# A change to a kernel

A Trainium2 kernel in raw Bass. Each change is traced through the code before it is run; then its result is given, and at the end why.

## The inputs

From the reference program:

~~~python
D_MODEL = 1024
BATCH = 1
SEQ = 1024
DEPTH = 1
D_MIX = D_MODEL
ATT_HEADS = 8
ATT_KV_HEADS = 2
ATT_HEAD_DIM = D_MIX // 16
ATT_WIDTH = ATT_HEADS * ATT_HEAD_DIM
ATT_KV_WIDTH = ATT_KV_HEADS * ATT_HEAD_DIM
WINDOW = 128
MLSTM_HEADS = 4
MLSTM_WIDTH = D_MIX - ATT_WIDTH
MLSTM_HEAD_DIM = MLSTM_WIDTH // MLSTM_HEADS
MLSTM_CHUNK = 64
QK_CONV_WIDTH = 4
IN_COLS = ATT_WIDTH + 2 * ATT_KV_WIDTH + 4 * MLSTM_WIDTH + 2 * MLSTM_HEADS
X_HEADS = 4
X_HEAD_DIM = D_MODEL // X_HEADS
MEM_LEN = 256
D_FF = 2816
FFN_CONV_WIDTH = 3
RMS_EPS = 1e-6
NEG_BIG = -1e30
CHUNK = 64
HEAD_DIM = 64
D_RWKV = 512
D_ATT = 512
D_MIX_2 = D_RWKV + D_ATT
N_RWKV_HEADS = D_RWKV // HEAD_DIM
N_ATT_HEADS = D_ATT // HEAD_DIM
LORA_W = 64
LORA_A = 64
N_LEFT_CHUNKS = 8
BAND = (N_LEFT_CHUNKS + 1) * CHUNK
REL_CLIP = 128
N_REL = CHUNK + REL_CLIP
GN_EPS = 64e-5
D_SHIFT = 4 * D_RWKV + LORA_W + LORA_A
D_IN = D_SHIFT + 4 * D_ATT
_drawn_inputs = setup_inputs
def setup_inputs(seed=0):
    out = dict(first_inputs(seed))
    for name, value in second_inputs(seed + 1).items():
        if name != "x":
            out[name + "_2"] = value
    return out
def setup_inputs(seed=0):
    import zlib
    import numpy as np
    out = dict(_drawn_inputs(seed))
    spreads = {}
    factors = {'norm_mix_g': 6.933,
     'conv_qk_b': 41.621,
     'attn_sinks': 38.528,
     'norm_xattn_g': 8.0,
     'norm_mem_g': 8.0,
     'norm_ffn_g': 3.826,
     'conv_ffn_b': 5.488,
     'norm_final_g': 2.873,
     'b_ada_2': 4.604,
     'w2_2': 5.276,
     'k_k_2': 200.0,
     'k_a_2': 17.404,
     'lnx_g_2': 12.647,
     'lnx_b_2': 64.0,
     'q_norm_g_2': 22.724,
     'k_norm_g_2': 22.964,
     'rel_bias_2': 30.922}
    for name, (base, spread) in spreads.items():
        noise = np.random.default_rng([zlib.crc32(name.encode()), seed]).standard_normal(out[name].shape)
        drawn = base * np.exp(spread * noise) if base else spread * noise
        out[name] = jnp.asarray(drawn.astype(out[name].dtype))
    for name, factor in factors.items():
        out[name] = (out[name] * factor).astype(out[name].dtype)
    return out
~~~

## The kernel

This version passes the check below. Parts that the changes do not touch are left out, as marked.

~~~python
from contextlib import ExitStack
import concourse.bass as bass
from concourse import mybir
F32 = mybir.dt.float32
F32R = mybir.dt.float32r
TOTAL = 52736
ALU = mybir.AluOpType
ACT = mybir.ActivationFunctionType
AX = mybir.AxisListType
MUL, ADD, SUB, MAX, MIN = ALU.mult, ALU.add, ALU.subtract, ALU.max, ALU.min
EH = 0.6065306597126334
SC = 0.25 * 128.0 ** -0.5
NSLOT = 4
COLS = {}
ROWS = {}
CST = {}
def _lay(table, names):
    at = 0
# ... lines 19 to 22 left out
NCOLS = _lay(COLS, [("g_mix", 8), ("g_x", 8), ("g_mem", 8), ("g_ffn", 8), ("g_fin", 8), ("g_n2", 8), ("c", 8),
                    ("b_ada", 24), ("convw", 32), ("convb", 8), ("fw", 66), ("fb", 22), ("mu", 17), ("w0", 4),
                    ("a0", 4), ("kk", 4), ("ka", 4), ("rk", 4), ("qng", 1), ("kng", 1), ("bg", 1), ("gmin", 1), ("gexp", 1)])
NROWS = _lay(ROWS, [("sinks", 8), ("lng", 512), ("lnb", 512)])
NCST = _lay(CST, [("I", 128), ("ones", 128), ("bo", 2), ("mst", 128), ("selh", 512), ("selp", 512)])
NSMALL = 800 + -(NCOLS + NROWS + NCST) % 16
X0 = NCOLS + NROWS + NCST + 32 + NSMALL
PIECES = [X0, 8192, 2048 * NSLOT, 16384, (TOTAL - X0 - 32768) // 16 * 16]
G0 = X0 + 8192
W0 = G0 + NSLOT * 2048
WN = sum(PIECES[3:])
# ... lines 34 to 40 left out
    def on(self, name, *event, by=1):
        self.n[name] = self.n.get(name, 0) + by
        assert self.value.setdefault((name, *event), self.n[name]) == self.n[name], (name, event)
        return self.sem(name), by
    def also(self, name, *event):
        assert self.value.setdefault((name, *event), self.n[name]) == self.n[name], (name, event)
    def at(self, name, *event):
        assert not self.strict or (name, *event) in self.value, (name, event)
        return self.sem(name), self.value.get((name, *event), 1)
# ... lines 50 to 69 left out
    def wait_ge(self, sem, value):
        if self.seen.get(id(sem), 0) < value:
            self.seen[id(sem)] = value
            self.eng.wait_ge(sem, value)
# ... lines 74 to 100 left out
class Memory:
    def __init__(self, nc, ctx, d):
        self.SB, self.SR, self.d = [], [], d
        for i, n in enumerate(PIECES):
            with nc.sbuf_tensor(f"SB{i}", [128, n], F32) as t:
                self.SB.append(t)
            self.SR.append(ctx.enter_context(nc.sbuf_tensor(f"SR{i}", [128, n], F32R)))
# ... lines 108 to 111 left out
        at = 0
        self.fixed = {}
        for name, n in (("cols", NCOLS), ("rows", NROWS), ("cst", NCST), ("mod", 24), ("gs2", 8), ("small", NSMALL)):
            self.fixed[name] = self.SB[0][:, at:at + n]
            at += n
        assert at == X0
        self.mod, self.gs2, self.small = (self.fixed[n] for n in ("mod", "gs2", "small"))
        self.I = self.cs("I")
# ... lines 120 to 129 left out
    def f32(self, a, n):
        return self.seen(self.SB, a, n)
    def f32r(self, a, n):
        return self.seen(self.SR, a, n)
    def work(self, a, n):
        return self.f32(W0 + a, n)
    def col(self, name, i=0, n=1):
        o = COLS[name][0] + i
        return self.fixed["cols"][:, o:o + n]
    def row(self, name, a=0, b=None):
        o, w = ROWS[name]
        return self.fixed["rows"][:, o + a:o + (w if b is None else b)]
# ... lines 142 to 147 stand in the diff
        return self.PS[:, 512 * b:512 * b + 512]
    def parts(self, a, b, n=512):
        hi, lo = ([self.f32r(o + k * n, n) for k in range(8)] for o in (a, b))
        fhi, flo = ([self.f32(o + k * n, n) for k in range(8)] for o in (a, b))
        return hi, lo, fhi, flo, self.f32(a, 8 * n)
# ... lines 153 to 161 left out
    def first(self):
        work, f32, small = self.work, self.f32, self.small
        self.xh = [[f32(X0 + 4096 * h + 512 * k, 512) for k in range(8)] for h in range(2)]
# ... lines 165 to 172 left out
        self.tmp = work(31784, 512)
        self.gate8 = [work(a, 512)[0:8, :] for a in (32296, 7168)]
        self.glog = work(7680, 512)[0:8, :]
        self.c32 = [small[:, a:a + 32] for a in (24, 56, 88, 544, 576, 608, 640, 672)]
        self.arow = small[:, 728:792]
# ... lines 178 to 183 stand in the diff
        self.dec = small[:, 384:416]
        self.XA = [self.akT, work(13312, 1024)]
        self.Cb = [v3(work(31784, 903), 7), v3(work(6144, 903), 7)]
        self.hbuf = [work(0, 1024), work(1024, 1024)]
# ... lines 188 to 192 left out
        self.HA0, self.HX = self.parts(W0 + 4096, W0), self.parts(X0, X0 + 4096)
# ... lines 194 to 202 left out
    def second(self):
        work, f32, small = self.work, self.f32, self.small
        part = lambda a, b: [tiles(v3(x, 4)) for x in (work(a, 2048), b)]
        self.rr4 = [v3(work(16384, 2048), 4), v3(f32(X0, 2048), 4)]
        self.rr = [tiles(x) for x in self.rr4]
        self.kk, self.vv, self.aa = (part(a, work(a, 2048)) for a in (18432, 20480, 24576))
        self.sg = part(22528, f32(X0 + 2048, 2048))
        self.kn, self.rot = part(26624, work(8192, 2048)), part(28672, work(10240, 2048))
        self.yaT = v3(work(0, 4096), 4)
        self.atts = [[f32(G0 + 2048 * u + 1024 * i, 1024) for i in range(2)] for u in (0, 1)]
        self.av = [f32(G0 + 2048 * u + 1024 * i, 1024) for u in (2, 3) for i in range(2)]
        self.BTs = [work(4096, 1280), work(5376, 1280)]
# ... lines 215 to 221 stand in the diff
        self.lo, self.hsq = work(31746, 512), work(32258, 512)
        self.mun = small[:, 512:529]
        self.PLc, self.bon = v3(small[:, 544:608], 4), v3(small[:, 608:672], 8)
        m2 = self.m2
# ... lines 226 to 236 left out
        hs = lambda h: slice(512 * h, 512 * h + 512)
        self.sets = [[self.rot[0]], [self.rot[1], [self.lo, self.hsq, self.pads_s[0][:, 0:512], self.pads_s[1][:, 0:512]]]]
        self.src2 = [self.rr[h] + [self.yaT[:, j, hs(h)] for j in range(4)] for h in range(2)]
        self.OP2 = [self.parts(W0 + 8192, W0 + 12288)[0:2], self.parts(W0 + 26624, W0 + 22528)[0:2]]
        self.back = [tiles(v3(f32(X0 + 4096, 4096), 8)), tiles(v3(work(4096, 4096), 8))]
class Job:
    def __init__(self, name, w, c0, cn, count, src, ready, step, drain, N=512, K=8, cut=8, rows=128, dst=None,
                 view=None, func=ACT.Copy, scale=1.0, wait=(), half=0, base=0):
# ... lines 245 to 253 left out
        self.src, self.ready, self.gain, self.st, self.T, self.before = src, ready, gain, st, T, before
        self.hi, self.lo, self.sq, self.to, self.squares = parts
# ... lines 256 to 259 left out
    def __init__(self, src, ready, free, col, dst, at, l2=False, late=()):
        self.src, self.ready, self.free, self.col, self.at = src, ready, list(free), col, at
# ... lines 262 to 264 left out
def tables(m):
# ... lines 266 to 268 left out
    hs = lambda h: slice(512 * h, 512 * h + 512)
    UP = lambda e, name: [("upto", e, name)]
    for h in range(2):
# ... lines 272 to 306 left out
        for name, c0, count, dst, base in (("lo", 2048, 1, [[m.lo], [m.lo]], 16), ("r", 0, 4, m.rr, 0), ("k", 512, 4, m.kk, 4),
# ... lines 308 to 394 left out
def work(step):
# ... lines 396 to 418 left out
            "win_s": [("pe", 0.9), ("v", 2.0)], "win_x": [("a", 3.0)], "win_p": [("v", 1.6)],
            "win_t": [("pe", 0.9), ("a", 0.6), ("v", 0.5)], "win_o": [("pe", 0.9), ("a", 0.4)]}[name]]
    if name[:6] == "cross_":
        return {"cross_s": [("pe", 3.5), ("v", 1.6)], "cross_x": [("a", 2.0)], "cross_p": [("v", 1.6)],
                "cross_t": [("pe", 0.9), ("a", 0.6), ("v", 0.3)], "cross_o": [("pe", 3.6), ("a", 1.1), ("v", 1.25)]}[name]
# ... lines 424 to 436 stand in the diff
        "ada_mm": [("pe", 1.0), ("v", 0.2)], "ada_t": [("pe", 0.1), ("v", 0.1)], "ev_gate": [("v", 0.7)], "ev_scaled": [("v", 0.75), ("a", 0.3)], "ev_conv_m": [("a", 0.6), ("v", 2.9)],
        "conv_t": [("a", 0.65)], "conv_o": [("v", 0.7)],
        "ev_add": [("v", 0.7)], "ev_out": [("v", 0.75)], "rms_sq": [("a", 5.0)], "rms_add": [("v", 1.25)],
# ... lines 440 to 447 stand in the diff
        "pre_t0": [("v", 0.7)], "pre_up": [("pe", 0.95), ("v", 0.84)], "pre_add": [("pe", 0.95), ("v", 0.84)],
        "pre_turn": [("pe", 0.95), ("v", 0.84)], "seq_x": [("pe", 2.7), ("v", 0.7)], "seq_u": [("pe", 0.93), ("a", 0.6)],
        "seq_z": [("pe", 1.5), ("v", 1.7)], "seq_mean": [("v", 2.2)], "seq_sq": [("a", 0.65)], "seq_var": [("v", 0.85), ("a", 1.5)],
        "seq_norm": [("v", 0.9)], "seq_gain": [("g", 6.3)], "seq_out": [("pe", 0.44), ("v", 0.7)],
# ... lines 452 to 454 left out
class Order:
# ... lines 456 to 482 left out
    def flow(self, main, *sides):
        sides = [[self.busy["pe"], i, g, False] for i, g in enumerate(sides)]
        live = sides + ([[0.0, len(sides), main, True]] if main else [])
        while live:
# ... lines 487 to 501 left out
            for step in steps:
# ... lines 503 to 505 left out
                chained = step[0][:3] == "ev_" or step[0] == "hs_sum"
# ... lines 507 to 666 left out
    def gates(self):
# ... lines 668 to 672 left out
        yield [("gates_scan", b)]
        yield [("gates_max",)]
        yield [("gates_exp",)]
# ... lines 676 to 678 left out
        yield [("gates_t", b, free)]
        self.done.add("gates")
    def mlstm(self, *heads):
        for h in heads:
            yield from self.after("att", "gates")
            for first, second, e, f in (("ml_e", "ml_q", ("ml.v", "e", h), ("ml.v", "dec", h)),
                                        ("ml_s", "ml_k", ("ml.v", "sc", h), ("ml.a", "kt", h))):
                for name, event in ((first, e), (second, f)):
# ... lines 687 to 690 left out
                    if name == "ml_e":
                        yield [("ml_x", h)]
# ... lines 693 to 742 left out
    def cross(self, n):
        if n:
            yield from self.after(("cs", n - 1))
        yield from self.after("kv", f"q{n // 4}")
        yield from self.room((self.pairs, 1), (self.P, 1))
        self.done.add(("cs", n))
# ... lines 749 to 814 left out
    def head_norm(self, tag, places):
# ... lines 816 to 820 left out
        for j in range(n):
            yield [("hs_sum", tag, j, b, bfree), *[("hs_sq", tag, j + 1)] * (j < n - 1 and not s.l2)]
        places.give(b, ("hs.v", "mean", tag) if not s.l2 else ("hs.a", "root", tag))
        yield [("hs_fin", tag, b)]
        yield from self.room((places, 1))
        b, free = places.take()
        places.give(b, ("hs.v", "rr", tag))
        yield [("hs_t", tag, b, free)]
        for j in range(n):
# ... lines 830 to 832 left out
            yield [("hs_o", tag, j, b, free)]
        self.done.add(tag)
        return []
    def norm_qk(self, h, j):
# ... lines 837 to 840 left out
        before = f"qk{h}{j - 1}" if j else "qk03" if h else "kk0"
# ... lines 842 to 899 left out
    def lora(self, half, places):
        yield [("lora_t", half)]
        for j in range(4):
            yield from self.room((places, 2))
            got = []
            for q in range(2):
                got.append(places.take())
                places.give(got[q][0], ("lora.a", "s", half, q, j))
            yield [("lora", half, j, got)]
            self.done.add(("lora", half, j))
    def prepare(self, half, places):
# ... lines 911 to 913 left out
        for j in range(4 + ahead):
            if j < 4:
                yield from self.after(("lora", half, j), *["v1"] * (half and j % 2))
# ... lines 917 to 1002 left out
    def rotated(self, half):
# ... lines 1004 to 1017 left out
        if half:
            for i in range(2):
                self.P.give(3 + i, ("hs.pe", "o", "kk1", 3), ("lora.pe", 1, 3), ("prep.v", "9", 1, 3))
                self.PT.give(2 + i, ("hs.pe", "o", "kk1", 3), ("prep.v", "9", 1, 3), ("prep.g", "c", 1, 3), ("prep.pe", 1, 3))
    def lora_of(self, half):
        if half:
            yield from self.after("lo1", "clear", ("read", 3))
        else:
            yield from self.after("consts", "lo0")
        yield from self.lora(half, self.eight)
    def clear(self):
# ... lines 1029 to 1032 left out
        self.done.add("clear")
# ... lines 1034 to 1053 left out
    def compose(self):
# ... lines 1055 to 1087 left out
        self.flow(chain(T("down1"), self.flagged("end1", ("mark", "down1"), ("mun",)), self.after("n20"), T("lo0"), T("k0"), T("r0"),
                        T("v0"), T("g0"), self.projs(0)),
                  chain(self.last_norms(0), self.flagged("spill0", ("spill", 0))), self.rotated(0), self.lora_of(0), chain(self.after("kk0"), self.norms_qk(0)))
# ... lines 1091 to 1094 left out
        self.flow(chain(self.projs(1), T("g1"), T("lo1"), self.clear(), T("r1"), self.after(("read", 3)), T("k1"), T("v1"), self.gemmN("av12"), self.opens()),
# ... lines 1096 to 1108 left out
def tensor_program(pe, w, m, S, o):
    on, at, bank, pair, cs = S.on, S.at, m.bank, m.pair, m.cs
# ... lines 1111 to 1148 left out
    def sums(tag, out):
        n = o.norms[tag]
        w.wait_ge(*at("cst", 0))
        w.wait_ge(*at("rms.v", "add", tag, 2))
        for t in range(n.T // 128):
            i = pe.matmul(out[:, t:t + 1], n.sq[0][:, 128 * t:128 * t + 128], cs("ones")[:, 0:1], start=True, stop=True)
        i.then_inc(*on("rms.pe", "sum", tag))
# ... lines 1156 to 1159 left out
    def rms_row(tag, b, free):
# ... lines 1161 to 1164 left out
        pe.matmul(pair(b)[:, 0:n.T], cs("ones"), n.sq[1], start=True, stop=True).then_inc(*on("rms.pe", "row", tag))
# ... lines 1166 to 1170 left out
    def last_row(h, b, free):
        for e in S.each(free):
            w.wait_ge(*e)
        for i, tag in enumerate((f"fin{h}", f"n2{h}")):
            w.wait_ge(*at("rms.v", "diag", tag))
            pe.matmul(pair(b)[:, 512 * i:512 * i + 512], cs("ones"), o.norms[tag].sq[1], start=True, stop=True).then_inc(
# ... lines 1177 to 1244 left out
    def gates_f(b, free):
        w.wait_ge(*at("gates.v", "lf", 1))
        w.wait_ge(*at("cst", 0))
# ... lines 1248 to 1252 left out
    def gates_t(b, free):
        iR, fR, bR, mR, c1, wi = m.R
        for e in S.each(free):
            w.wait_ge(*e)
        for q, (src, ready) in enumerate(((c1, ("gates.v", "c1")), (iR, ("gates.a", "ws")), (fR, ("gates.a", "em")))):
            w.wait_ge(*at(*ready))
            for t in range(8):
                c = q * 32 + t * 4
# ... lines 1261 to 1280 stand in the diff
            for n in range(2):
                w.wait_ge(*at("conv.v", "o", f"mqk{n}", t))
        for e in S.each(free):
            w.wait_ge(*e)
# ... lines 1285 to 1367 left out
    def hs_sum(tag, j, b, free):
# ... lines 1369 to 1373 left out
        for t in range(4):
            c = t * 2 * n + 2 * j
            i = pe.matmul(bank(b)[:, c:c + 2], sq[:, t * 128:(t + 1) * 128], cs("bo"), start=True, stop=True)
        i.then_inc(*on("hs.pe", "sum", tag, j))
    def hs_t(tag, b, free):
# ... lines 1379 to 1384 left out
            c = s.at + t * n
            i = transpose(bank(b)[0:n, t * 128:(t + 1) * 128], m.small[:, c:c + n])
        i.then_inc(*on("hs.pe", "t", tag))
    def hs_o(tag, j, b, free):
        n = 2 * len(o.heads[tag].src)
# ... lines 1390 to 1396 stand in the diff
        k0 = (n + 1) * 128 - W
        q_, k_ = m.atts[j % 2]
        w.wait_ge(*at(f"bl{j % 2}", j))
        for _, free in banks:
            for e in S.each(free):
# ... lines 1402 to 1428 left out
    def lora(half, j, got):
        w.wait_ge(*at("lw", 0))
        w.wait_ge(*at("lora.a", "tanh", half))
        for q in range(2):
            for e in S.each(got[q][1]):
                w.wait_ge(*e)
            i = pe.matmul(bank(got[q][0]), m.lw[64 * q:64 * q + 64, 128 * j:128 * j + 128],
                          m.lo[64 * q:64 * q + 64, :], start=True, stop=True)
        i.then_inc(*on("lora.pe", half, j))
    def prep_m(half, j, b, free):
# ... lines 1439 to 1441 left out
        for t in range(4):
            c = t * 8 + 2 * j
            i = pe.matmul(bank(b)[:, c:c + 2], m.sets[half][j % len(m.sets[half])][3][:, t * 128:(t + 1) * 128], cs("bo"), start=True, stop=True)
# ... lines 1445 to 1486 left out
    def pre_ar(cp, got):
        products(cp, got, [(m.aa[cp // 4], x[cp // 4]) for x in (m.sg, m.rr)]).then_inc(*on("pre.pe", "ar", cp))
    def pre_mm(cp, got):
        products(cp, got, [(m.sg[cp // 4], m.aa[cp // 4])]).then_inc(*on("pre.pe", "mm", cp))
    def pre_kn(cp, got):
        products(cp, got, [(m.kk[cp // 4], x[cp // 4]) for x in (m.sg, m.rr)]).then_inc(*on("pre.pe", "kn", cp))
# ... lines 1493 to 1511 left out
    def seq_x(cp, par, b, free, yb, yfree, zb, zfree):
# ... lines 1513 to 1523 left out
        for j in range(4):
            pe.matmul(by_head(yb, j), m.rr[cp // 4][j][:, sl], m.Zb[:, j, :], start=(j == 0), stop=False,
# ... lines 1526 to 1569 left out
    do = dict(mark=lambda name: S.mark("pe", name), mm=mm, mmN=mmN, rms_sum=rms_sum, rms_row=rms_row, last_sum=last_sum,
              last_row=last_row, ada_mm=ada_mm, ada_t=ada_t, av_t=av_t, win_s=win_s,
              win_t=win_t, win_o=win_o, gates_f=gates_f, gates_t=gates_t, ml_e=ml_e, ml_q=ml_q, ml_s=ml_s, ml_k=ml_k,
              ml_v=ml_v, ml_n=ml_n, ml_o=ml_o, cross_s=cross_s, cross_t=cross_t, cross_o=cross_o, hs_sum=hs_sum, hs_t=hs_t,
              hs_o=hs_o, band_s=band_s, band_t=band_t, band_o=band_o, lora=lora, prep_m=prep_m, pre_x=pre_x,
# ... lines 1575 to 1580 left out
def vector_program(v, w, m, S, o):
    on, at, bank, pair, small = S.on, S.at, m.bank, m.pair, m.small
    split = [0]
    def slab(q):
        limit = min(q + 3, o.wall if q < o.wall else len(o.slabs))
        while split[0] < limit:
# ... lines 1587 to 1589 left out
            if parts:
                a = G0 + 2048 * (p % NSLOT)
                w.wait_ge(*at("split.a", p))
                v.tensor_tensor(m.f32r(a, kn * cn), m.f32(a, kn * cn), m.f32r(a + 1024, kn * cn).bitcast(F32),
                                SUB).then_inc(*on("split.v", p))
    def raw(k):
        hi, lo, _, to, _ = m.RAW
        def low(i):
            w.wait_ge(*at("raw.a", "hi", i))
            v.tensor_tensor(lo[i], to[i], hi[i].bitcast(F32), SUB).then_inc(*on("raw.v", "lo", i))
        w.wait_ge(*at("cols", 0))
# ... lines 1601 to 1611 left out
    def ev_gate(j, t, b, q):
        w.wait_ge(*at("gemm.pe", q))
        w.wait_ge(*at("cols", 0))
# ... lines 1615 to 1627 left out
    def conv(j, t, c, K, pads, weight, bias, tail):
# ... lines 1629 to 1637 left out
        w.wait_ge(*at("cols", 0))
# ... lines 1639 to 1655 left out
    def ev_up(j, t, b, q):
# ... lines 1657 to 1661 left out
        v.tensor_tensor(m.glo[t], g, m.ghi[t].bitcast(F32), SUB).then_inc(*on("ffn.v", "lo", j.half, t))
# ... lines 1663 to 1703 left out
    def rms_sum(tag, b, free):
        n = o.norms[tag]
        w.wait_ge(*at("rms.pe", "sum", tag))
# ... lines 1707 to 1715 left out
    def rms_out(tag, k, b):
        n = o.norms[tag]
        def low(i):
            w.wait_ge(*at("rms.a", "hi", tag, i))
            v.tensor_tensor(n.lo[i], n.to[i], n.hi[i].bitcast(F32), SUB).then_inc(*on("rms.v", "lo", tag, i))
        w.wait_ge(*at("cols", 0))
# ... lines 1722 to 1730 left out
    def last_sum(h, b, free):
        f, n = o.norms[f"fin{h}"], o.norms[f"n2{h}"]
        q, q2 = f.st[:, 0:4], f.st[:, 4:8]
        w.wait_ge(*at("rms.pe", "sum", f"n2{h}"))
# ... lines 1735 to 1747 left out
    def last_out(h, k, b):
        f, n = o.norms[f"fin{h}"], o.norms[f"n2{h}"]
        def low(i):
            w.wait_ge(*at("rms.a", "hi", f"n2{h}", i))
            v.scalar_tensor_tensor(out=n.lo[i], in0=n.to[i], scalar=m.mod[:, i:i + 1], in1=n.hi[i].bitcast(F32), op0=ADD,
                                   op1=SUB).then_inc(*on("rms.v", "lo", f"n2{h}", i))
        w.wait_ge(*at("cols", 0))
# ... lines 1755 to 1772 left out
    def ada_t(n, b, free):
        ps, t = half(n % 2), n // 2 * 4
        w.wait_ge(*at("ada.pe", "t", n))
        w.wait_ge(*at("cols", 0))
# ... lines 1777 to 1821 left out
    def gates_log(h):
        w.wait_ge(*at("gates.a", "ln", h))
        v.scalar_tensor_tensor(out=m.gate8[h], in0=m.gate8[h], scalar=m.col("gmin")[0:8, :], in1=m.glog, op0=MIN, op1=SUB).then_inc(
            *on("gates.v", "lf", h))
    def gates_scan(b):
        iR, _, bR, mR, c1, wi = m.R
# ... lines 1828 to 1832 left out
        v.tensor_tensor_scan(bR, wi, f, 0.0, MUL, ADD).then_inc(*on("gates.v", "b"))
        w.wait_ge(*at("gates.a", "i", 1))
        v.tensor_tensor_scan(mR, f, iR, 0.0, ADD, MAX).then_inc(*on("gates.v", "m"))
    def gates_max():
        iR, fR, bR, mR, c1, wi = m.R
# ... lines 1838 to 1840 left out
        v.tensor_tensor(c1, iR, bR, SUB).then_inc(*on("gates.v", "c1"))
        v.tensor_tensor(bR, bR, mR, SUB).then_inc(*on("gates.v", "R1"))
    def gates_exp():
        iR, fR, R1, mR, c1, wi = m.R
        w.wait_ge(*at("gates.v", "R1"))
        v.tensor_tensor(h8(wi), h8(R1), m.M9[:, 0:8].unsqueeze(2).to_broadcast([4, 8, 128]), ADD).then_inc(
# ... lines 1847 to 1856 stand in the diff
    def ml_e(h, b, free):
        E = m.XA[h % 2]
        w.wait_ge(*at("ml.pe", "e", h))
        w.wait_ge(*at("gates.v", "mc"))
        mlstm_free(h)
        for c in range(8):
            i = v.scalar_tensor_tensor(out=E[:, c * 128:(c + 1) * 128], in0=pair(b)[:, c * 128:(c + 1) * 128],
                                       scalar=m.mc[:, 0, c, h:h + 1], in1=m.cs("mst"), op0=ADD, op1=ADD)
        i.then_inc(*on("ml.v", "e", h))
    def ml_q(h, b, free):
# ... lines 1867 to 1915 left out
    def mix_part(h, k):
        hi, lo = m.MX[h][0:2]
        w.wait_ge(*at("mix.a", "hi", h, k))
        v.tensor_tensor(lo[k], m.mixs[k][:, 512 * h:512 * h + 512], hi[k].bitcast(F32), SUB).then_inc(*on("mix.v", "lo", h, k))
# ... lines 1920 to 1938 left out
    def cross_o(n, b, free, q):
        w.wait_ge(*at("cross.a", "hi", n))
        v.tensor_tensor(crossed(1, n), h8(pair(b)), crossed(0, n).bitcast(F32), SUB).then_inc(*on("cross.v", "lo", n))
    def hs_fin(tag, b):
# ... lines 1943 to 1949 left out
        else:
            w.wait_ge(*at("hs.pe", "sum", tag, len(s.src) - 1))
            v.tensor_scalar(st, bank(b)[:, 0:n], 1.0 / 64, 1e-6, MUL, ADD).then_inc(*on("hs.v", "mean", tag))
            w.wait_ge(*at("hs.a", "root", tag))
        v.reciprocal(st, st).then_inc(*on("hs.v", "rcp", tag))
    def hs_t(tag, b, free):
        s = o.heads[tag]
        n = 2 * len(s.src)
# ... lines 1958 to 1964 stand in the diff
        w.wait_ge(*at("cols", 0))
        for e in S.each([*s.ready(j), *s.late]):
            w.wait_ge(*e)
        v.scalar_tensor_tensor(out=s.dst[j], in0=s.src[j], scalar=s.col(j), in1=bank(b), op0=MUL,
                               op1=MUL).then_inc(*on("hs.v", "o", tag, j))
# ... lines 1970 to 1995 left out
    def mun():
        w.wait_ge(*at("cols", 0))
        v.tensor_scalar(m.mun, m.col("mu", 0, 17), -1.0, 1.0, MUL, ADD).then_inc(*on("shift.v", "mun"))
        v.tensor_scalar(m.col("qng"), m.col("qng"), 0.125, None, MUL).then_inc(*on("shift.v", "qng"))
    def prep_a(half, j):
        sets = m.sets[half]
        A, B, C, D = sets[j % len(sets)]
        aa, kk, sg, rr = m.aa[half][j], m.kk[half][j], m.sg[half][j], m.rr[half][j]
        w.wait_ge(*at("lora.a", "s", half, 1, j))
        w.wait_ge(*at("cols", 0))
        for e in S.each(rotation_free(half)):
            w.wait_ge(*e)
        if j % len(sets):
            for e in (("lora.pe", 1, 3), ("hs.pe", "sum", "qk13", 1), ("shift.v", "o", "v1", 3)):
# ... lines 2010 to 2014 left out
        v.tensor_scalar(A, aa, 1.0, m.col("ka", j), SUB, MUL).then_inc(*on("prep.v", "1a", half, j))
# ... lines 2016 to 2018 left out
        w.wait_ge(*at("lora.a", "s", half, 0, j))
        w.wait_ge(*at("rs64", 0))
        v.tensor_tensor_scan(B, m.rs64, sg, 0.0, MUL, ADD).then_inc(*on("prep.v", "4", half, j))
        w.wait_ge(*at("prep.v", "4", half, j))
        v.tensor_tensor(A, B, sg, SUB).then_inc(*on("prep.v", "5", half, j))
        w.wait_ge(*at("prep.v", "1", half, j))
        w.wait_ge(*at("shift.v", "o", f"r{half}", j))
        v.scalar_tensor_tensor(out=D, in0=rr, scalar=m.col("rk", j), in1=kk, op0=MUL, op1=MUL).then_inc(
# ... lines 2027 to 2133 left out
    def seq_mean(cp, yb):
# ... lines 2135 to 2147 left out
        v.tensor_tensor(h8(y), h8(y), by_head(st[:, 0:8]), SUB).then_inc(*on("seq.v", "s3", cp))
# ... lines 2149 to 2165 left out
    def fin_part(h, k, mark):
        hi, lo = m.OP2[h]
        w.wait_ge(*at("fin.a", "hi", h, k))
        v.tensor_tensor(lo[k], m.src2[h][k], hi[k].bitcast(F32), SUB).then_inc(*on("fin.v", "lo", h, k))
    do = dict(mark=lambda name: S.mark("v", name), slab=slab, raw=raw, ev_scaled=ev_scaled, ev_gate=ev_gate, ev_add=ev_add, ev_swish=ev_swish,
# ... lines 2171 to 2173 left out
              gates_log=gates_log, gates_scan=gates_scan, gates_max=gates_max, gates_exp=gates_exp, gates_t=gates_t,
              ml_e=ml_e, ml_q=ml_q, ml_s=ml_s, ml_v=ml_v, ml_n=ml_n, ml_o=ml_o, win_p=win_p, mix_part=mix_part, cross_s=cross_s, cross_p=cross_p,
              cross_t=cross_t, cross_o=cross_o, hs_fin=hs_fin, hs_t=hs_t, hs_o=hs_o, band_s=band_s,
# ... lines 2177 to 2182 left out
def scalar_program(a, w, m, S, o):
    on, at, bank, pair, small = S.on, S.at, m.bank, m.pair, m.small
    split = [0]
    def load():
        for name in ("cst", "cols", "rows"):
            a.dma_start(m.fixed[name], m.d[name]).then_inc(*on(name, 0, by=16))
    def slab(q):
        limit = min(q + 3, o.wall if q < o.wall else len(o.slabs))
        while split[0] < limit:
# ... lines 2192 to 2194 left out
            if parts:
                at_ = G0 + 2048 * (p % NSLOT)
                w.wait_ge(*at(f"slot{p % NSLOT}", p))
                a.activation(m.f32r(at_ + 1024, kn * cn), m.f32(at_, kn * cn), ACT.Copy).then_inc(*on("split.a", p))
# ... lines 2199 to 2208 left out
        a.activation(j.dst(t), bank(b), ACT.Tanh, scale=0.5).then_inc(*on("gemm.a", "tanh", j.name, t))
    def ev_conv_m(j, t, b, q, c):
# ... lines 2211 to 2213 left out
        a.activation(m.pads_m[c % 2][:, 3:515], bank(b), ACT.Copy).then_inc(*on("gemm.a", "ev", j.name, t))
    def raw(k):
# ... lines 2216 to 2219 left out
        a.activation(hi[k], m.RAW[3][k], ACT.Copy).then_inc(*on("raw.a", "hi", k))
# ... lines 2221 to 2232 left out
    def ev_conv_f(j, t, b, q, c):
# ... lines 2234 to 2236 left out
        a.activation(m.pads_f[c % 2][:, 2:514], bank(b), ACT.Copy).then_inc(*on("gemm.a", "ev", j.name, t))
        w.wait_ge(*at("conv.v", "tap", j.name, t, 2))
        a.activation(j.dst(t), j.dst(t), ACT.Silu).then_inc(*on("conv.a", "silu", j.name, t))
    def ev_up(j, t, b, q):
        w.wait_ge(*at("gemm.v", "ev", j.name, t))
        a.activation(m.ghi[t], m.gf[t], ACT.Copy).then_inc(*on("ffn.a", "hi", j.half, t))
    def ev_shift(j, t, b, q, c):
# ... lines 2244 to 2246 left out
        a.activation(m.pads_s[c % 2][:, 1:513], bank(b), ACT.Copy).then_inc(*on("gemm.a", "ev", j.name, t))
# ... lines 2248 to 2267 left out
    def rms_out(tag, k, b):
        n = o.norms[tag]
        w.wait_ge(*at("rms.v", "o", tag, k))
        a.activation(n.hi[k], n.to[k], ACT.Copy).then_inc(*on("rms.a", "hi", tag, k))
# ... lines 2272 to 2280 left out
    def ada_c():
        w.wait_ge(*at("cols", 0))
# ... lines 2283 to 2287 left out
    def av_t(h, b, free):
        w.wait_ge(*at("win.pe", "av", h))
        a.activation(m.avt[:, 4 * h:4 * h + 4, :], v3(bank(b), 4), ACT.Copy).then_inc(*on("win.a", "av", h))
# ... lines 2291 to 2299 left out
    def win_t(n, jp, b, free, p, q, qfree):
# ... lines 2301 to 2303 left out
        a.activation(m.PTv[q][:, 0:512], pair(b)[:, 0:512], ACT.Copy).then_inc(*on("win.a", "pt", n, jp))
    def win_o(n, jp, b, free, q):
        w.wait_ge(*at("win.pe", "o", n, jp))
        a.activation(m.aqT[:, 2 * jp:2 * jp + 2, n * 128:(n + 1) * 128], v3(bank(b)[:, 0:256], 2), ACT.Copy).then_inc(
            *on("win.a", "o", n, jp))
    def gates_f(b, free):
        for n in range(2):
            w.wait_ge(*at("gates.v", "lf", n))
        for e in S.upto("pe", "g"):
            w.wait_ge(*e)
        for n in range(2):
            a.activation(m.R[0][:, 512 * n:512 * n + 512], m.gate8[n][0:4, :], ACT.Copy).then_inc(*on("gates.a", "i", n))
    def gates_log(h):
        x = m.glog
        w.wait_ge(*at("gemm.v", "ev", f"gate{h}", 0))
        w.wait_ge(*at("cols", 0))
        for e in [*S.upto("pe", "ha"), *([S.at("gates.v", "lf", 0)] if h else [])]:
            w.wait_ge(*e)
        a.activation(x, m.gate8[h], ACT.Abs).then_inc(*on("gates.a", "abs", h))
        w.wait_ge(*at("gates.a", "abs", h))
        a.activation(x, x, ACT.Exp, bias=m.col("gexp")[0:8, :], scale=-1.0).then_inc(*on("gates.a", "exp", h))
        w.wait_ge(*at("gates.a", "exp", h))
        a.activation(x, x, ACT.Ln, bias=1.0).then_inc(*on("gates.a", "ln", h))
    def gates_exp():
# ... lines 2328 to 2337 stand in the diff
        a.activation(E, E, ACT.Exp).then_inc(*on("ml.a", "E", h))
    def ml_k(h, b, free):
        w.wait_ge(*at("ml.pe", "k", h))
        w.wait_ge(*at("gates.v", "mc"))
        for e in S.each([("upto", "pe", "att"), ("upto", "a", "att")] + ([("ml.pe", "o", h - 2)] if h > 1 else [])):
            w.wait_ge(*e)
        for c in range(8):
            sl = slice(c * 128, (c + 1) * 128)
            i = a.activation(m.Pv[h % 2][:, sl], pair(b)[:, sl], ACT.Copy, scale=m.mc[:, 1, c, h:h + 1])
# ... lines 2347 to 2353 left out
    def mix_part(h, k):
# ... lines 2355 to 2357 left out
        a.activation(m.MX[h][0][k], m.mixs[k][:, 512 * h:512 * h + 512], ACT.Copy).then_inc(*on("mix.a", "hi", h, k))
# ... lines 2359 to 2367 left out
    def cross_t(n, b, free, p, q, qfree):
# ... lines 2369 to 2371 left out
        a.activation(m.PTv2[q][:, 0:512], pair(b)[:, 0:512], ACT.Copy).then_inc(*on("cross.a", "pt", n))
    def cross_o(n, b, free, q):
# ... lines 2374 to 2377 left out
        a.activation(hi, h8(pair(b)), ACT.Copy).then_inc(*on("cross.a", "hi", n))
    def hs_sq(tag, j):
        s = o.heads[tag]
        w.wait_ge(*at("cols", 0))
        for e in S.each([*s.ready(j), *([*s.free, *s.late] if s.l2 else [("hs.pe", "sum", tag, j - 1)] if j else s.free)]):
            w.wait_ge(*e)
        a.activation(s.dst[j] if s.l2 else m.hsq, s.src[j], ACT.Square, scale=s.col(j) if s.l2 else 1.0).then_inc(*on("hs.a", "sq", tag, j))
    def hs_fin(tag, b):
# ... lines 2386 to 2388 left out
        if s.l2:
            w.wait_ge(*at("hs.pe", "sum", tag, len(s.src) - 1))
# ... lines 2391 to 2400 left out
    def band_t(j, n, a_, b, free, p, q, qfree):
# ... lines 2402 to 2405 left out
        a.activation(m.PTv3[q][:, 0:W], pair(b)[:, 0:W], ACT.Copy).then_inc(*on("band.a", "pt", j, n, a_))
    def lora_t(half):
        w.wait_ge(*at("shift.v", "o", f"lo{half}", 0))
        a.activation(m.lo[0:64, :], m.lo[0:64, :], ACT.Tanh).then_inc(*on("lora.a", "tanh", half))
    def lora(half, j, got):
        w.wait_ge(*at("lora.pe", half, j))
        for e in S.each([*o.staged[4 + j], ("pre.pe", "kn", 3)] if half else [("upto", "pe", "down1")]):
            w.wait_ge(*e)
        for q in range(2):
            a.activation((m.sg, m.aa)[q][half][j], bank(got[q][0]), ACT.Sigmoid, bias=m.col(("w0", "a0")[q], j)).then_inc(
                *on("lora.a", "s", half, q, j))
# ... lines 2417 to 2438 left out
    def pre_x(cp, i, b, free):
        w.wait_ge(*at("pre.pe", "x", cp, i))
        pair_free(cp)
        a.activation(m.per[cp % 2][("vt", "kt", "bt")[i]], bank(b), ACT.Copy).then_inc(*on("pre.a", "x", cp, i))
    def pre_v(cp, got):
        NVR = m.per[cp % 2]["NVR"]
        w.wait_ge(*at("pre.pe", "v", cp))
        for i in range(2):
            a.activation(NVR[:, 512 * i:512 * i + 512], bank(got[i][0]), ACT.Copy).then_inc(*on("pre.a", "nv", cp, i))
    def seq_u(cp, par, b, free):
# ... lines 2449 to 2452 left out
        a.activation(m.Us[ps, :], bank(b)[ps, :], ACT.Copy).then_inc(*on("seq.a", "u", cp, par))
# ... lines 2454 to 2462 left out
    def fin_part(h, k, mark):
# ... lines 2464 to 2466 left out
        a.activation(m.OP2[h][0][k], m.src2[h][k], ACT.Copy).then_inc(*on("fin.a", "hi", h, k))
    do = dict(mark=lambda name: S.mark("a", name), load=load, slab=slab, raw=raw, ev_scaled=ev_scaled, ev_copy=ev_copy, ev_swish=ev_swish,
              ev_conv_m=ev_conv_m, conv_t=conv_t, ev_conv_f=ev_conv_f, ev_up=ev_up, ev_shift=ev_shift, ev_out=ev_out, rms_sq=rms_sq,
              rms_sum=rms_sum, rms_out=rms_out, last_sum=last_sum, last_out=last_out, ada_c=ada_c, av_t=av_t, win_x=win_x, win_t=win_t, win_o=win_o, gates_f=gates_f,
              gates_log=gates_log, gates_exp=gates_exp, ml_x=ml_x, ml_k=ml_k, ml_n=ml_n, mix_part=mix_part,
              cross_x=cross_x, cross_t=cross_t, cross_o=cross_o, hs_sq=hs_sq, hs_fin=hs_fin, band_x=band_x,
              band_t=band_t, lora_t=lora_t, lora=lora, prep_a=prep_a, pre_x=pre_x, pre_v=pre_v,
# ... lines 2474 to 2477 left out
def gpsimd_program(g, w, m, S, o):
    on, at = S.on, S.at
# ... lines 2480 to 2485 left out
    def prep_b(half, j):
# ... lines 2487 to 2492 left out
        g.tensor_tensor(m.rr[half][j], m.rr[half][j], B, MUL).then_inc(*on("prep.g", "c", half, j))
# ... lines 2494 to 2510 left out
def sync_program(sp, w, m, S, o):
    on, at, d = S.on, S.at, m.d
    fetched = [0]
    def load():
        for i in range(4):
            sp.dma_start(v3(m.f32(X0 + 1024 * i, 1024), 2),
                         d["xT"][256 * i:256 * i + 256, 0:512].rearrange("(k p) n -> p k n", p=128)).then_inc(*on(f"xp{i}", 0, by=16))
    def load_x1():
        sp.dma_start(v3(m.f32(X0 + 4096, 4096), 8), d["xT"][:, 512:1024].rearrange("(k p) n -> p k n", p=128)).then_inc(
# ... lines 2520 to 2536 left out
    def gates_f(b, free):
        for e in S.upto("pe", "g"):
            w.wait_ge(*e)
        sp.dma_start(m.R[5], d["reset128"]).then_inc(*on("rs128", 0, by=16))
# ... lines 2541 to 2561 left out
    def consts():
        spilled()
        for name, to, what in (("lw", m.lw, "lora"), ("rs64", m.rs64, "reset64"), ("m2", m.m2, "m2")):
# ... lines 2565 to 2648 left out
def host_layout(inputs):
    import numpy as np
    f = {k: np.asarray(v) for k, v in inputs.items()}
    def colv(v, k):
        return v.reshape(k, 128).T
    s = np.zeros((128, NCOLS), np.float32)
# ... lines 2655 to 2668 left out
    for name, key in (("qng", "q_norm_g_2"), ("kng", "k_norm_g_2")):
        put(name, np.concatenate([f[key][0], f[key][0]])[:, None])
    put("bg", np.concatenate([f["b_gate_if"][0], np.zeros(120, np.float32)])[:, None])
    rows8 = (np.arange(128) < 4)[:, None]
    put("gmin", np.where(rows8, 3e38, 0.0))
    put("gexp", np.where(rows8, -1e30, 0.0))
    order = [4 * a + j for j in range(4) for a in range(2)]
    sk = f["attn_sinks"][0]
    sinks = np.concatenate([sk[[2 * jp, 2 * jp + 1, 4 + 2 * jp, 5 + 2 * jp]] for jp in range(2)])
    lng = f["lnx_g_2"][0]
    lnb = f["lnx_b_2"][0]
    rows = np.concatenate([sinks, lng, lnb])
    rows = np.ascontiguousarray(np.broadcast_to(rows, (128, NROWS)))
    cst = np.zeros((128, NCST), np.float32)
    def putc(name, m):
        o, w = CST[name]
        cst[:m.shape[0], o:o + w] = m
    p = np.arange(128)
    putc("I", np.eye(128))
# ... lines 2688 to 2696 stand in the diff
    alibi = np.concatenate([np.where(ok, -slopes[h] * dist, -1e30) for jp in range(2)
                            for h in (2 * jp, 2 * jp + 1, 4 + 2 * jp, 5 + 2 * jp)], axis=1).astype(np.float32)
    r128 = np.ones((4, 1024), np.float32)
    r128[:, ::128] = 0
    r64 = np.ones((128, 512), np.float32)
    r64[:, ::64] = 0
    t, u = p[:, None] % 64, np.arange(64)[None]
# ... lines 2704 to 2708 left out
    m2 = np.concatenate([m.astype(np.float32) for m in ms], axis=1)
    rb = f["rel_bias_2"][0]
    kq = np.arange(640)
    dd = p[:, None] + 512 - kq[None]
    idx = np.clip(np.clip(dd, -63, 128) + 63, 0, 191)
    hi = (p[:, None] >= 64)
    bad = (hi & (kq[None] < 64)) | (~hi & (kq[None] >= 576))
    band = np.where(bad, np.float32(-1e30), rb[:, idx]).transpose(1, 0, 2).reshape(128, 8 * 640)
    perm = np.concatenate([np.arange(64) + 64 * h for h in [4 * a + j for j in range(4) for a in range(2)]])
# ... lines 2718 to 2722 left out
    return {
        "xT": f["x"][0].T, "memT": f["mem"][0].T, "cols": s, "rows": rows, "cst": cst, "alibi": alibi,
# ... lines 2725 to 2727 left out
        "w_out2": f["w_out_2"][0], "lora": np.concatenate([f["w2_2"][0], f["a2_2"][0]], axis=0),
# ... lines 2729 to 2744 left out
~~~

## The check

Each version is built for the chip and then run in the instruction-level simulator with its race detector on. The run must end, and the outputs must be finite and agree with the reference within bounds. A version can fail by a data race, a semaphore race, a deadlock, NaN or inf, wrong values, a read of memory that it has not written, or a refusal by the build. The simulator fills memory that was never written with NaN and refuses most reads of bytes that still belong to an earlier tile. The race detector takes semaphore waits and drains, with what follows from them, as order. Queue order serves between TensorE's matmuls and transposes, except in the row-tile case below; on another engine it does not order a compute instruction's write after an earlier compute instruction's read, whatever the distance. It also counts as data races, when nothing orders them, two engines on one PSUM bank and 32-partition quadrant, reads included; two matmuls from different row tiles of one tiling mode into one bank and quadrant; and two Pool instructions in which different Q7 cores both read or both write the same 16 partitions, the cores being counted from each operand's start partition. A wait on an engine's compute instruction covers its earlier compute instructions. Most reads of SBUF or PSUM bytes last written under another tensor's name are refused, padding included.

## Change 1, to the kernel above

~~~diff
--- before.py
+++ after.py
@@ -142,6 +142,9 @@
     def cs(self, name, a=0, b=None):
         o, w = CST[name]
         return self.fixed["cst"][:, o + a:o + (w if b is None else b)]
+    def select(self, name, a, n):
+        o = sum((NCOLS, NROWS)) + CST[name][0] + a
+        return self.SR[0][:, o:o + n]
     def pair(self, b):
         return self.PS[:, 1024 * b:1024 * b + 1024]
     def bank(self, b):
@@ -178,6 +181,7 @@
         self.alib = work(0, 2048)
         self.Pv, self.PTv = ([work(a, 1024) for a in x] for x in ((2048, 3072, 6144), (4096, 5120)))
         self.R = [f32(X0 + 1024 * i, 1024)[0:4, :] for i in range(6)]
+        self.Rs = [self.f32r(X0 + 6144 + 1024 * i, 1024) for i in range(2)]
         self.M9 = small[0:4, 256:265]
         self.mcs = small[:, 288:384]
         self.mc = self.mcs.rearrange("p (q t h) -> p q t h", q=3, t=8)
@@ -215,7 +219,8 @@
         self.PTv3 = [work(a, 640) for a in (6656, 7296, 30720, 31360)]
         self.Pv3 = [work(22528 + 640 * i, 640) for i in range(3)] + [f32(X0 + 4096 + 640 * i, 640) for i in range(2)]
         self.staging = [f32(X0 + 512 * i, 512) for i in range(8)]
-        self.lw, self.rs64, self.hrr = (f32(X0 + 4096 + 512 * i, 512) for i in range(3))
+        self.lw, self.rs64 = (f32(X0 + 4096 + 512 * i, 512) for i in range(2))
+        self.hrr = self.f32r(X0 + 5120, 512)
         self.ggb = [f32(X0 + 5632 + 512 * i, 512) for i in range(2)]
         self.m2, M = f32(X0 + 6656, 640), f32(X0 + 7296, 512)
         self.pads_s = [work(30720, 513), work(31233, 513)]
@@ -424,13 +429,13 @@
     if name == "mix_part":
         return [("a", 0.6), ("v", 0.7)]
     if name[:3] == "ml_":
-        return {"ml_e": [("pe", 1.7), ("v", 2.8)], "ml_x": [("a", 1.5)], "ml_q": [("pe", 1.7), ("v", 1.4)],
+        return {"ml_e": [("pe", 0.45), ("v", 2.8)], "ml_x": [("a", 1.5)], "ml_q": [("pe", 0.45), ("v", 1.4)],
                 "ml_s": [("pe", 1.75), ("v", 1.22)], "ml_k": [("pe", 0.9), ("a", 3.1)], "ml_o": [("pe", 0.9), ("v", 1.22)],
                 "ml_v": [("pe", 1.7), ("v", 2.7)], "ml_n": [("pe", 3.7), ("a", 0.7), ("v", 2.2)]}[name]
     if name[:6] == "gates_":
         return {"gates_f": [("pe", 1.8), ("a", 1.2)], "gates_log": [("a", 4.0), ("v", 0.7)],
-                "gates_scan": [("v", 4.6)], "gates_max": [("v", 2.8)], "gates_exp": [("a", 1.1), ("v", 2.4), ("a", 2.1)],
-                "gates_t": [("pe", 2.6), ("v", 0.3)]}[name]
+                "gates_scan": [("v", 4.6)], "gates_max": [("v", 2.8)], "gates_exp": [("a", 2.1), ("v", 3.6), ("a", 3.1)],
+                "gates_t": [("pe", 2.6), ("v", 1.5)]}[name]
     return {
         "av_t": [("pe", 0.7), ("a", 0.6)],
         "slab": [("a", 1.05), ("v", 1.22)], "ev_copy": [("a", 0.6)], "ev_swish": [("a", 0.6), ("v", 0.75)],
@@ -440,8 +445,8 @@
         "rms_sum": [("pe", 0.5), ("v", 0.2), ("a", 1.5), ("v", 0.9)],
         "rms_row": [("pe", 0.9)], "last_sum": [("pe", 0.9), ("v", 1.0), ("a", 1.5), ("v", 1.5)], "last_row": [("pe", 1.8)],
         "last_out": [("v", 2.3), ("a", 0.65)], "hs_sq": [("a", 0.65)],
-        "hs_sum": [("pe", 0.9)], "hs_fin": [("v", 0.2), ("a", 1.5), ("v", 0.2)], "hs_t": [("pe", 0.45), ("v", 0.7)],
-        "hs_o": [("pe", 0.86), ("v", 0.75)], "lora_t": [("a", 1.9)], "lora": [("pe", 0.9), ("a", 0.75), ("a", 0.75)],
+        "hs_sum": [("pe", 0.9)], "hs_fin": [("v", 0.2), ("a", 1.5), ("v", 0.2)], "hs_t": [("pe", 0.45), ("v", 1.4)],
+        "hs_o": [("pe", 0.23), ("v", 0.75)], "lora_t": [("a", 1.9)], "lora": [("pe", 0.9), ("a", 0.75), ("a", 0.75)],
         "prep_a": [("v", 3.9), ("a", 1.9)], "prep_m": [("pe", 0.9)], "prep_b": [("v", 1.6)], "prep_bon": [("v", 0.2)],
         "pre_x": [("pe", 0.44), ("a", 0.6)], "pre_ar": [("pe", 0.95), ("v", 1.38)], "pre_mm": [("pe", 0.48), ("v", 0.84)],
         "pre_kn": [("pe", 0.95), ("v", 1.38)], "pre_i": [("v", 1.38)], "pre_v": [("pe", 1.9), ("a", 1.2)],
@@ -1261,20 +1266,20 @@
                 i = transpose(bank(b)[:, c:c + 4], src[:, t * 128:(t + 1) * 128])
         i.then_inc(*on("gates.pe", "t"))
     def ml_e(h, b, free):
-        w.wait_ge(*at("gates.v", "R1"))
+        w.wait_ge(*at("gates.v", "el"))
         for e in S.each(free):
             w.wait_ge(*e)
         for n in range(2):
-            i = pe.matmul(pair(b)[:, 512 * n:512 * n + 512], cs("selh", 128 * h, 128 * h + 128)[0:4, :],
-                          m.R[2][:, 512 * n:512 * n + 512], start=True, stop=True)
+            i = pe.matmul(pair(b)[:, 512 * n:512 * n + 512], m.select("selh", 128 * h, 128)[0:36, :],
+                          m.Rs[0][0:36, 512 * n:512 * n + 512], start=True, stop=True)
         i.then_inc(*on("ml.pe", "e", h))
     def ml_q(h, b, free):
-        w.wait_ge(*at("gates.a", "wi"))
+        w.wait_ge(*at("gates.v", "ql"))
         for e in S.each(free):
             w.wait_ge(*e)
         for n in range(2):
-            i = pe.matmul(pair(b)[:, 512 * n:512 * n + 512], cs("selh", 128 * h, 128 * h + 128)[0:4, :],
-                          m.R[5][:, 512 * n:512 * n + 512], start=True, stop=True)
+            i = pe.matmul(pair(b)[:, 512 * n:512 * n + 512], m.select("selh", 128 * h, 128)[0:36, :],
+                          m.Rs[1][0:36, 512 * n:512 * n + 512], start=True, stop=True)
         i.then_inc(*on("ml.pe", "q", h))
     def ml_s(h, b, free):
         for t in (h, 4 + h):
@@ -1390,7 +1395,7 @@
         w.wait_ge(*at("hs.v", "rr", tag))
         for e in S.each(free):
             w.wait_ge(*e)
-        pe.matmul(bank(b), cs("selp", 128 * j, 128 * j + 128)[0:n, :], m.hrr[0:n, :], start=True,
+        pe.matmul(bank(b), m.select("selp", 128 * j, 128)[0:32 + n, :], m.hrr[0:32 + n, :], start=True,
                   stop=True).then_inc(*on("hs.pe", "o", tag, j))
     def band_s(j, n, banks, p, st):
         W = 128 * min(5, n + 1)
@@ -1847,10 +1852,14 @@
             *on("gates.v", "wi"))
         v.tensor_tensor(h8(iR), h8(c1), h8(R1)[:, :, 127:128].to_broadcast([4, 8, 128]), ADD).then_inc(
             *on("gates.v", "ws"))
+        w.wait_ge(*at("gates.a", "eh"))
+        v.tensor_tensor(m.Rs[0][32:36, :], R1, m.Rs[0][0:4, :].bitcast(F32), SUB).then_inc(*on("gates.v", "el"))
     def gates_t(b, free):
         w.wait_ge(*at("gates.pe", "t"))
         v.tensor_copy(m.mcs[:, 0:64], bank(b)[:, 0:64]).then_inc(*on("gates.v", "mc0"))
         v.tensor_scalar(m.mcs[:, 64:96], bank(b)[:, 64:96], 2.0, None, MUL).then_inc(*on("gates.v", "mc"))
+        w.wait_ge(*at("gates.a", "qh"))
+        v.tensor_tensor(m.Rs[1][32:36, :], m.R[5], m.Rs[1][0:4, :].bitcast(F32), SUB).then_inc(*on("gates.v", "ql"))
     def mlstm_free(h):
         for e in S.each([("upto", "pe", "att"), ("upto", "a", "att")] + ([("ml.pe", "o", h - 2)] if h > 1 else [])):
             w.wait_ge(*e)
@@ -1958,7 +1967,9 @@
         w.wait_ge(*at("hs.pe", "t", tag))
         for e in S.each(s.free):
             w.wait_ge(*e)
-        v.tensor_copy(m.hrr[0:n, :], bank(b)[0:n, :]).then_inc(*on("hs.v", "rr", tag))
+        v.tensor_copy(m.hrr[0:n, :], bank(b)[0:n, :]).then_inc(*on("hs.v", "rh", tag))
+        w.wait_ge(*at("hs.v", "rh", tag))
+        v.tensor_tensor(m.hrr[32:32 + n, :], bank(b)[0:n, :], m.hrr[0:n, :].bitcast(F32), SUB).then_inc(*on("hs.v", "rr", tag))
     def hs_o(tag, j, b, free):
         s = o.heads[tag]
         w.wait_ge(*at("hs.pe", "o", tag, j))
@@ -2328,10 +2339,14 @@
         iR, fR, bR, mR, c1, wi = m.R
         w.wait_ge(*at("gates.v", "m"))
         a.activation(fR, mR, ACT.Exp, scale=-1.0).then_inc(*on("gates.a", "em"))
+        w.wait_ge(*at("gates.v", "R1"))
+        a.activation(m.Rs[0][0:4, :], m.R[2], ACT.Copy).then_inc(*on("gates.a", "eh"))
         w.wait_ge(*at("gates.v", "wi"))
         a.activation(wi, wi, ACT.Exp).then_inc(*on("gates.a", "wi"))
         w.wait_ge(*at("gates.v", "ws"))
         a.activation(iR, iR, ACT.Exp).then_inc(*on("gates.a", "ws"))
+        w.wait_ge(*at("gates.a", "wi"))
+        a.activation(m.Rs[1][0:4, :], wi, ACT.Copy).then_inc(*on("gates.a", "qh"))
     def ml_x(h):
         E = m.XA[h % 2]
         w.wait_ge(*at("ml.v", "e", h))
@@ -2688,9 +2703,9 @@
     putc("ones", np.ones((128, 128)))
     putc("bo", (p[:, None] // 64 == np.arange(2)[None]) * 1.0)
     putc("mst", np.where(p[:, None] <= p[None], 0.0, -1e30))
-    putc("selh", (np.arange(4)[:, None] == (np.arange(512) // 128)[None]) * 1.0)
+    putc("selh", (np.arange(36)[:, None] % 32 == (np.arange(512) // 128)[None]) * 1.0)
     q = np.arange(512)
-    putc("selp", (np.arange(8)[:, None] == (2 * (q // 128) + (q % 128) // 64)[None]) * 1.0)
+    putc("selp", (np.arange(40)[:, None] % 32 == (2 * (q // 128) + (q % 128) // 64)[None]) * 1.0)
     slopes = 2.0 ** (-np.arange(1, 9, dtype=np.float32))
     dist = p[:, None] + 128 - np.arange(256)[None]
     ok = (dist >= 0) & (dist < 128)
~~~

### Trace

1. Hunks in order.
 - `select` is new: it slices `self.SR[0]` at `NCOLS + NROWS + CST[name][0] + a`.
 - `m.Rs` is new: two F32R views at X0+6144 and X0+7168, 1024 columns each.
 - `m.hrr` moves from `f32` to `f32r` at the same X0+5120, 512 columns.
 - The cost table changes figures only.
 - TensorE `ml_e` and `ml_q` take 36 rows of `select("selh", ...)` and of `Rs[0]`, `Rs[1]`, and wait on `gates.v` "el" and "ql".
 - TensorE `hs_o` takes 32+n rows of `select("selp", ...)` and of `m.hrr`.
 - VectorE `gates_exp`, `gates_t` and `hs_t` gain subtractions writing from partition 32, with events "el", "ql" and "rr".
 - ScalarE `gates_exp` gains copies "eh" and "qh".
 - The host constants `selh` and `selp` gain a second block of ones from row 32.

2. Does `select` point at the intended columns? The fixed order is cols, rows, cst. NCOLS sums as 56 (seven 8s) + 24 + 32 + 8 + 66 + 22 + 17 + 20 (w0, a0, kk, ka, rk) + 5 = 250. NROWS = 8 + 512 + 512 = 1032. So cst starts at 1282. Inside it, I 128, ones 128, bo 2 and mst 128 put selh at 386 and selp at 898. `select("selh", 384, 128)` covers 2052 to 2180, inside piece 0, whose size is X0. The address closes. It equals the address that `cs` uses.

3. Are the selectors right? `np.arange(36) % 32 == h` is true at rows h and 32+h. Rows 4 to 31 give 4 to 31, never 0 to 3, so they are zero. For h=0 the ones are at rows 0 and 32; for h=3, at rows 3 and 35. For `selp`, block j has ones at 2j, 2j+1, 32+2j and 33+2j. With n=8 the read is 40 rows, exactly the rows written. With a smaller n and j < n/2, the same ones stay within the read. The sum is high part plus low part, as intended.

4. Who writes the selector bytes under the name that `select` reads? In `Memory`, each piece has two tensors at matching places: `nc.sbuf_tensor(f"SB{i}", [128, n], F32)` and `nc.sbuf_tensor(f"SR{i}", [128, n], F32R)`. The fixed areas are assigned by `self.fixed[name] = self.SB[0][:, at:at + n]`. ScalarE's `load` fills cst, cols and rows among them: `a.dma_start(m.fixed[name], m.d[name]).then_inc(*on(name, 0, by=16))`. The writer's name for the cst bytes is therefore SB0. `select` returns `self.SR[0][:, o:o + n]`, name SR0, and no hunk adds a write through `SR[0]`.

5. Does the printed code read across the names elsewhere, so that such a read might be harmless? The slab split reads `m.f32(at_, ...)` for its DMA-loaded source and writes `m.f32r(at_ + 1024, ...)`. VectorE reads that part as `m.f32r(a + 1024, ...).bitcast(F32)`, that is, as an SR view bitcast to F32, although an SB view of the bytes exists. It then writes `m.f32r(a, ...)`. `raw`, `rms_out`, `mix_part` and `fin_part` likewise use `hi[i].bitcast(F32)` on SR data. The names are kept apart by a bitcast on the writer's tensor. The check states that most reads of SBUF or PSUM bytes last written under another tensor's name are refused. `select` has no bitcast from SB0, so this suspicion stays open as a failure at the first matmul using it.

6. What of rows 4 to 31 of `Rs`? Rows 0 to 3 come from "eh"/"qh" and rows 32 to 35 from "el"/"ql", both through SR. The middle rows keep older data. `self.HX = self.parts(X0, X0 + 4096)` has F32R low parts `lo[4..7]` on exactly X0+6144 to X0+8192. If those are the last writes, the rows are finite, carry the SR name and are multiplied by zero. The full sequence of writers is in lines left out, so no finding is made here.

7. What of rows n to 31 of `hrr`? `hs_t` writes rows 0 to n−1 and 32 to 31+n only. With n=8, rows 8 to 31 at X0+5120 are read by `m.hrr[0:32 + n, :]`. Before the change, `m.hrr[0:n, :]` read only what was written. Printed users of these bytes are both kinds: F32 `xh[1]` and `load_x1`'s DMA on the SB side, HX's low parts on the SR side. A last write through SB would be refused here as well. The deciding order is left out, so this is a second, possible site of the same kind.

8. Waits in the gates chain. ScalarE: "m" → em; R1 → eh; "wi" → wi; "ws" → ws; own "wi" → qh. VectorE: R1 is issued in `gates_max`, then wi and ws, then a wait on eh, then el. Eh needs only "m" and R1, both earlier, so there is no cycle. Qh waits for nothing from `gates_t`, whose VectorE part waits qh before ql. TensorE's `ml_e` waits el, which follows eh; `ml_q` waits ql, which follows qh. Raw reads of `R1` by el are covered by the earlier R1 wait. Closed by `w.wait_ge(*at("gates.a", "eh"))` and its "qh" twin.

9. `hs_t`: the copy increments "rh", VectorE waits for it, and the subtraction increments "rr". The bank is released by `places.give(b, ("hs.v", "rr", tag))`, now the later read, and `hs_o` waits "rr". The PSUM input counts once, with the other input in SBUF. The new subtractions in gates have both SBUF inputs at partition 0, the same quadrant, and output at 32. No quadrant fault follows.

10. Could the build refuse the F32R operand? Both operands of each new matmul are F32R, starting at partition 0 with 512 moving columns, one bank each. The selector values are 0 and 1, so values lose nothing. Whether a builder check wants a rounding producer behind the DMA-loaded constant is not stated by the Trainium skill, so the forecast does not rest on it.

11. Weighing. Ordering, arithmetic and bank release hold. The certain fault is step 4: the first `ml_e` or `hs_o` reached reads SR0 bytes that only SB0 has written, on every schedule. The stale middle rows of `hrr` are a possible second fault of the same class. The forecast is a refused read; a builder refusal over the unrounded F32R constant is the main alternative.

Verdict before the run: it reads memory that it has not written, or goes out of bounds (chance of passing: 12 in 100).

### Result

The version read memory that it had not written, or went out of bounds.

~~~text
RuntimeError: Attempt to read data for sbuf tensor SR0 (id: 7) accessed memory that's potentially conflicting with
  - SB0 (line 105, 
~~~

## Trying a fix

Step 4 found it. The cut message names read tensor SR0, id 7, and conflicting writer SB0, line 105: `select` reads piece 0 through SR, whereas `load` filled it through SB. Steps 6 and 7 leave unwritten middle rows of `m.Rs` and `m.hrr` with the same risk, so those are written too.

~~~diff
--- before.py
+++ after.py
@@ -1968,4 +1968,7 @@
         for e in S.each(s.free):
             w.wait_ge(*e)
+        v.tensor_scalar(m.hrr[0:32, :], m.select("selp", 0, 512)[0:32, :].bitcast(F32), 0.0, None, MUL).then_inc(
+            *on("hs.v", "rz", tag))
+        w.wait_ge(*at("hs.v", "rz", tag))
         v.tensor_copy(m.hrr[0:n, :], bank(b)[0:n, :]).then_inc(*on("hs.v", "rh", tag))
         w.wait_ge(*at("hs.v", "rh", tag))
@@ -2341,4 +2344,11 @@
         a.activation(fR, mR, ACT.Exp, scale=-1.0).then_inc(*on("gates.a", "em"))
         w.wait_ge(*at("gates.v", "R1"))
+        w.wait_ge(*at("cst", 0))
+        a.activation(m.select("selh", 0, 1024), m.cs("selh", 0, 1024), ACT.Copy).then_inc(*on("gates.a", "sel"))
+        w.wait_ge(*at("gates.a", "sel"))
+        for i in range(2):
+            a.activation(m.Rs[i][0:32, :], m.select("selh", 0, 1024)[0:32, :].bitcast(F32), ACT.Copy, scale=0.0).then_inc(
+                *on("gates.a", "zero", i))
+        w.wait_ge(*at("gates.a", "zero", 1))
         a.activation(m.Rs[0][0:4, :], m.R[2], ACT.Copy).then_inc(*on("gates.a", "eh"))
         w.wait_ge(*at("gates.v", "wi"))
~~~

The 1024 selector columns become SR0 data before `eh`, and TensorE reaches them through `el`. Zero writes give every middle row an SR writer, and their own waits order the copies that follow. No space is added. The risks are a left-out reader of the selectors through `cs`, a left-out release that does not cover the new locations of `Rs`, and a numerical bound. These leave a fair chance of a second fault. Chance of passing: 77 in 100.

The patched version passed the check.

The pass confirms that an SR0 write, ordered before the selectors are read, removes the refusal; no chip ran it. Line 105 in the message is where `Memory` allocates the SB tensors, not where they are written; that `load` is the writer comes from the code. That `ScalarE` copy rewrites 0 and 1 in place, so for the named read it only quiets the check. The zero fills of `Rs` and `hrr` guard against a guess at left-out writers. They put extra work and waits before `eh` and in each `hs_t`. No printed line shows another place to mend.

## Why change 1 failed

The deciding rule, that most reads of SBUF or PSUM bytes last written under another tensor's name are refused, comes from the check's text. Before the change the selector operands went through `cs`, which slices the same SB tensor that `load` fills, and `hs_o` read only the rows that `hs_t` wrote. For this named read only the checker objects: the address is the same, the values are 0 and 1, and TensorE's `gates_f` already waits for "cst" before the gates chain. No chip run shows it.

The trace in hindsight. The forecast was right. Step 4 decided it, with the address from step 2 (250 + 1032 = 1282, `selh` at 386) recounting correctly. Step 7's possible second site in `hrr` and step 6's doubt over rows 4 to 31 of `Rs` rested on left-out lines. Both stay open: the patched version writes those rows itself, so its pass does not show whether either would have failed alone. Step 10's builder refusal did not stop this version, which reached a read error; it too was left as a guess.

To carry over. When a change reads SBUF bytes through a second tensor laid over them, as here for F32R matmul operands, check that the last write to those bytes before each read was made through that same tensor. When it widens the rows read, find the writer of the gap rows too.
